# A change to a kernel

A Trainium2 kernel in raw Bass for eight cores. Each change is traced through the code before it is run; then its result is given, and at the end why.

## The reference

~~~python
import math
import jax, jax.numpy as jnp
from jax import lax
import numpy as np
D_MODEL = 1024
BATCH = 8
SEQ = 4096
DEPTH = 2
D_MIX = D_MODEL
D_A = D_MIX // 2
D_B = D_MIX - D_A
GROUP_DIM = 64
K_A = 3
K_B = 31
N_MEM = 256
N_XHEADS = 4
XHEAD_DIM = D_MODEL // N_XHEADS
D_FF = 4 * D_MODEL
D_IN = 3 * D_A + 2 * D_B
EPS = 1e-6
kernel_name = "hybrid_shortconv_conformer_memxattn"
def rms_norm(x, g):
    x32 = x.astype(jnp.float32)
    y = x32 * lax.rsqrt(jnp.mean(x32 * x32, axis=-1, keepdims=True) + EPS)
    return (y * g.astype(jnp.float32)).astype(x.dtype)
def layer_norm(x, g, b):
    x32 = x.astype(jnp.float32)
    mu = jnp.mean(x32, axis=-1, keepdims=True)
    var = jnp.mean(jnp.square(x32 - mu), axis=-1, keepdims=True)
    y = (x32 - mu) * lax.rsqrt(var + EPS)
    return (y * g.astype(jnp.float32) + b.astype(jnp.float32)).astype(x.dtype)
def causal_dwconv(x, w):
    k, c = w.shape
    return lax.conv_general_dilated(
        x, w.reshape(k, 1, c).astype(x.dtype),
        window_strides=(1,), padding=[(k - 1, 0)],
        dimension_numbers=("NWC", "WIO", "NWC"),
        feature_group_count=c)
def mixer_block(u, w_in, conv_a_w, conv_b_w, conv_b_bias, ln_b_g, ln_b_b, w_out):
    z = jnp.einsum("bsd,de->bse", u, w_in)
    b_a, c_a, h_a, v_b, g_b = jnp.split(
        z, [D_A, 2 * D_A, 3 * D_A, 3 * D_A + D_B], axis=-1)
    y_a = b_a * causal_dwconv(c_a * h_a, conv_a_w)
    glu = v_b * jax.nn.sigmoid(g_b)
    cb = causal_dwconv(glu, conv_b_w) + conv_b_bias.astype(glu.dtype)
    y_b = jax.nn.silu(layer_norm(cb, ln_b_g, ln_b_b))
    y = jnp.concatenate([y_a, y_b], axis=-1)
    return jnp.einsum("bse,ed->bsd", y, w_out)
def memory_cross_attention(q_in, m, w_q, w_kv, w_xo):
    b, s, _ = q_in.shape
    q = jnp.einsum("bsd,de->bse", q_in, w_q).reshape(b, s, N_XHEADS, XHEAD_DIM)
    kv = jnp.einsum("bmd,de->bme", m, w_kv)
    k, v = jnp.split(kv, 2, axis=-1)
    k = k.reshape(b, N_MEM, N_XHEADS, XHEAD_DIM)
    v = v.reshape(b, N_MEM, N_XHEADS, XHEAD_DIM)
    scores = jnp.einsum("bshd,bmhd->bhsm", q, k).astype(jnp.float32) * (1.0 / math.sqrt(XHEAD_DIM))
    p = jax.nn.softmax(scores, axis=-1).astype(v.dtype)
    o = jnp.einsum("bhsm,bmhd->bshd", p, v).reshape(b, s, D_MODEL)
    return jnp.einsum("bse,ed->bsd", o, w_xo)
def sqrelu_mlp(u, w_up, w_down):
    h = jnp.square(jax.nn.relu(jnp.einsum("bsd,df->bsf", u, w_up)))
    return jnp.einsum("bsf,fd->bsd", h, w_down)
def setup_inputs(seed: int = 0) -> dict:
    key = jax.random.key(seed)
    ks = jax.random.split(key, 20)
    f32 = jnp.float32
    def nrm(k, shape, scale):
        return jax.random.normal(k, shape, f32) * scale
    def gain(k, shape):
        return 1.0 + 0.02 * jax.random.normal(k, shape, f32)
    res_scale = (2.0 * DEPTH) ** -0.5
    return {
        "x": nrm(ks[0], (BATCH, SEQ, D_MODEL), 1.0),
        "mem": nrm(ks[1], (BATCH, N_MEM, D_MODEL), 1.0),
        "norm_mix_g": gain(ks[2], (DEPTH, D_MODEL)),
        "w_in": nrm(ks[3], (DEPTH, D_MODEL, D_IN), D_MODEL ** -0.5),
        "conv_a_w": nrm(ks[4], (DEPTH, K_A, D_A), K_A ** -0.5),
        "conv_b_w": nrm(ks[5], (DEPTH, K_B, D_B), K_B ** -0.5),
        "conv_b_bias": nrm(ks[6], (DEPTH, D_B), 0.02),
        "ln_b_g": gain(ks[7], (DEPTH, D_B)),
        "ln_b_b": nrm(ks[8], (DEPTH, D_B), 0.02),
        "w_out": nrm(ks[9], (DEPTH, D_MIX, D_MODEL), D_MIX ** -0.5 * res_scale),
        "norm_x_g": gain(ks[10], (DEPTH, D_MODEL)),
        "norm_mem_g": gain(ks[11], (DEPTH, D_MODEL)),
        "w_q": nrm(ks[12], (DEPTH, D_MODEL, D_MODEL), D_MODEL ** -0.5),
        "w_kv": nrm(ks[13], (DEPTH, D_MODEL, 2 * D_MODEL), D_MODEL ** -0.5),
        "w_xo": nrm(ks[14], (DEPTH, D_MODEL, D_MODEL), D_MODEL ** -0.5 * res_scale),
        "norm_ffn_g": gain(ks[15], (DEPTH, D_MODEL)),
        "w_up": nrm(ks[16], (DEPTH, D_MODEL, D_FF), D_MODEL ** -0.5),
        "w_down": nrm(ks[17], (DEPTH, D_FF, D_MODEL), D_FF ** -0.5 * res_scale),
        "final_g": gain(ks[18], (D_MODEL,)),
    }
def reference(x, mem, norm_mix_g, w_in, conv_a_w, conv_b_w, conv_b_bias, ln_b_g, ln_b_b, w_out,
              norm_x_g, norm_mem_g, w_q, w_kv, w_xo, norm_ffn_g, w_up, w_down, final_g):
    h = x
    for l in range(DEPTH):
        u = rms_norm(h, norm_mix_g[l])
        h = h + mixer_block(u, w_in[l], conv_a_w[l], conv_b_w[l], conv_b_bias[l],
                            ln_b_g[l], ln_b_b[l], w_out[l])
        q_in = rms_norm(h, norm_x_g[l])
        m = rms_norm(mem, norm_mem_g[l])
        h = h + memory_cross_attention(q_in, m, w_q[l], w_kv[l], w_xo[l])
        h = h + sqrelu_mlp(rms_norm(h, norm_ffn_g[l]), w_up[l], w_down[l])
    return rms_norm(h, final_g)
~~~

## The kernel

This version passes the check below. Parts that the changes do not touch are left out, as marked.

~~~python
from contextlib import ExitStack
from collections import deque
import numpy as np
import concourse.bass as bass
import concourse.mybir as mybir
from concourse.bass_utils import run_bass_kernel_spmd
F32 = mybir.dt.float32
BF16 = mybir.dt.bfloat16
ALU = mybir.AluOpType
AF = mybir.ActivationFunctionType
AX = mybir.AxisListType
D = 1024
SEQ = 4096
NB = 8
NMEM = 256
DEPTH = 2
T = 512
NS = 2
TT = NS * T
# ... lines 20 to 22 left out
PH = 4
TAU = T // PH
CW = NS * TAU
NM = 9
HM = NM - 1
NG = 16
RING = 10
SLOT = 2 * NM * 128
GRAN = {"sb": 512, "ps": 2048, "wbf": 1}
C_G, C_V, C_C, C_H, C_B = 0, 2, 4, 6, 8
C_OUT = 10
C_UP = 14
C_DN = 30
C_K = 46
C_VP = 50
C_QT = 54
C_XO = 58
NW_L = 62
W_CONV = 0
W_AQ = 8
W_VW = 12
NWB_L = 16
V_MIX, V_X, V_FFN, V_MEM, V_CA, V_CBB, V_LNG, V_LNB = 0, 8, 16, 24, 32, 44, 60, 76
NV_L = 92
# ... lines 47 to 50 left out
class Ref:
    __slots__ = ("ap", "space", "lo", "hi", "quads")
    def __init__(self, ap, space, lo, hi, quads=(0, 1, 2, 3)):
        self.ap, self.space, self.lo, self.hi, self.quads = ap, space, lo, hi, quads
    def grans(self):
        g = GRAN[self.space]
        if self.space != "sb":
            return [(self.space, i) for i in range(self.lo // g, (self.hi - 1) // g + 1)]
        return [(i, q) for i in range(self.lo // g, (self.hi - 1) // g + 1) for q in self.quads]
class Buf:
    def __init__(self, arena, off, nelem, dt, stride=T):
        self.off, self.n, self.dt, self.stride = off, nelem, dt, stride
# ... lines 63 to 65 left out
        self.full = w if dt == F32 else w.bitcast(BF16)
    def ref(self, ap, lo, hi, quads=(0, 1, 2, 3)):
        return Ref(ap, "sb", self.off + lo * self.esz, self.off + hi * self.esz, quads)
    def r(self, lo=0, hi=None):
        hi = self.n if hi is None else hi
        return self.ref(self.full[:, lo:hi], lo, hi)
    def c(self, j, a=0, b=None):
        b = self.stride if b is None else b
        return self.r(j * self.stride + a, j * self.stride + b)
    def r3(self, j0, j1, a=0, b=None):
        b = self.stride if b is None else b
        ap = self.full[:, j0 * self.stride:j1 * self.stride].rearrange("p (c t) -> p c t", t=self.stride)[:, :, a:b]
        return self.ref(ap, j0 * self.stride + a, (j1 - 1) * self.stride + b)
class Sched:
# ... lines 80 to 86 left out
    def _needs(self, eng, reads, writes, is_dma):
        needs = {}
        def need(tok):
            if tok is None:
                return
            sem, val, who = tok
            if needs.get(sem.name, (None, 0))[1] < val:
                needs[sem.name] = (sem, val)
# ... lines 95 to 115 left out
    def _push(self, eng, needs, emit, sem, amt):
        waits = []
        kn = self.known[eng]
        for name, (s, v) in needs.items():
            if kn.get(name, 0) < v:
                kn[name] = v
                waits.append((s, v))
        self.streams[eng].append((waits, emit, sem, amt))
# ... lines 124 to 134 left out
    def op(self, eng, emit, reads=(), writes=(), dma_sem=None):
        is_dma = dma_sem is not None
        needs, need = self._needs(eng, reads, writes, is_dma)
        sem, amt, who = (dma_sem, 16, "dma") if is_dma else (self.esem[eng], 1, eng)
        prev = self.count.get(sem.name, 0)
        if is_dma and prev > 0:
            need((sem, prev, "dma"))
        self.count[sem.name] = prev + amt
        self._push(eng, needs, emit, sem, amt)
        self._note((sem, prev + amt, who), reads, writes)
    def dma_group(self, eng, items, sem):
        prev = self.count.get(sem.name, 0)
        total = prev + 16 * len(items)
        self.count[sem.name] = total
        for emit, reads, writes in items:
            needs, need = self._needs(eng, reads, writes, True)
            if prev > 0:
                need((sem, prev, "dma"))
            self._push(eng, needs, emit, sem, 16)
        for emit, reads, writes in items:
            self._note((sem, total, "dma"), reads, writes)
    def wait_all(self, eng, sems):
        waits = [(s, self.count.get(s.name, 0)) for s in sems if self.count.get(s.name, 0) > 0]
        self.streams[eng].append((waits, None, None, 0))
    def emit(self, eng, e):
        for waits, emit, sem, amt in self.streams[eng]:
            for s, v in waits:
                e.wait_ge(s, v)
            if emit is not None:
                emit(e).then_inc(sem, amt)
class Later:
    def __init__(self, fn):
        self.fn, self.done = fn, False
# ... lines 168 to 171 left out
def build_nc(ntiles=SEQ // TT, nlayers=DEPTH):
# ... lines 173 to 180 left out
    wbf = nc.dram_tensor("wbf", [DEPTH * NWB_L, 128, SLOT], BF16, kind="Internal").ap()
# ... lines 182 to 185 left out
    with es:
        ARENA_BYTES = 207 * 1024
        arena_t = es.enter_context(nc.sbuf_tensor("arena", [128, ARENA_BYTES // 4], F32))
        arena = arena_t[:, :]
        psums = [es.enter_context(nc.psum_tensor(f"ps{i}", [128, 512], F32)) for i in range(8)]
# ... lines 191 to 197 stand in the diff
        off = [0]
        def alloc(nelem, dt, stride=T):
            esz = 4 if dt == F32 else 2
            nb = (nelem * esz + 511) // 512 * 512
            o = off[0]
            off[0] += nb
            assert o + nb <= ARENA_BYTES, (o, nb)
            return Buf(arena, o, nelem, dt, stride)
# ... lines 206 to 210 left out
        gluh = [alloc(NG * HM, BF16, HM) for _ in range(DEPTH)]
        chh = [alloc(4 * 2, F32, 2) for _ in range(DEPTH)]
        rtok = alloc(4 * NS, F32, 1)
        dummy = alloc(128, F32, 128)
# ... lines 215 to 221 stand in the diff
        accb = [alloc(T, BF16) for _ in range(NS)]
        RA = [alloc(T, F32) for _ in range(NS)]
        RB = [alloc(T, F32) for _ in range(NS)]
        RC = [alloc(T, F32) for _ in range(NS)]
# ... lines 226 to 228 left out
        glu = alloc(4 * TT, BF16, TT)
        glc = alloc(NG * (HM + CW), BF16, HM + CW)
        cb = alloc(NG * CW, F32, CW)
        chb = [alloc(T + 2 * TAU, F32, TAU) for _ in range(3)]
        cva = [alloc(T, F32) for _ in range(4)]
        ycat = alloc(8 * TT, BF16, TT)
        U1 = off[0]
        off[0] = glu.off
        ln_s = alloc(2 * CW, F32, CW)
        ln_q = alloc(2 * CW, F32, CW)
        ln_sb = alloc(2 * CW, BF16, CW)
        ln_qb = alloc(2 * CW, BF16, CW)
        ln_m = alloc(CW, F32, CW)
        ln_v = alloc(CW, F32, CW)
        assert off[0] <= glc.off
        yb = Buf(arena, glc.off, NG * CW, BF16, CW)
        off[0] = U0
        PT = alloc(8 * TT, BF16, TT)
        pn = [alloc(4 * 512, BF16, 512) for _ in range(3)]
        smalls = [alloc(8, F32, 1) for _ in range(8)]
# ... lines 249 to 251 left out
        off[0] = U0
        hid = alloc(32 * TT, BF16, TT)
        assert off[0] <= U1
        off[0] = U1
        stgA = [Buf(arena, h[0].off, 4 * 2048, BF16, 2048), stgA1]
        stgW = [Buf(arena, h[1].off, 4 * 2048, BF16, 2048), stgW1]
        off[0] = H0
# ... lines 259 to 266 left out
        off[0] = U1
        vref = vec.r()
# ... lines 269 to 277 left out
        def next_ps():
            return psref(rot("ps", range(6)))
        def next_aux():
            return psref(6 + rot("aux", range(2)))
        def sub(ps, a, b):
            return Ref(ps.ap[:, a:b], "ps", ps.lo, ps.hi)
        def tmp():
            return rot("tmp", tmps)
# ... lines 286 to 297 stand in the diff
            pending.sort(key=lambda x: x[0])
            return lz
        def drain_bg():
            while bg:
                bg.popleft()()
        seq = []
        wb_ready = set()
        def w_id(l, c):
            return ("f", l * NW_L + c)
        def b_id(l, c):
            return ("b", l * NWB_L + c)
        def setup_order(l):
            o = []
            pend_q = []
            for hd in range(4):
                o += [w_id(l, C_K + hd), w_id(l, C_VP + hd)]
                if hd > 0:
                    o += [w_id(l, C_QT + hd - 1), w_id(l, C_XO + hd - 1)]
            return o + [w_id(l, C_QT + 3), w_id(l, C_XO + 3)]
        for ti in range(ntiles):
# ... lines 318 to 326 stand in the diff
                seq += [b_id(l, W_AQ + i) for i in range(4)]
                seq += [b_id(l, W_VW + i) for i in range(4)]
                if ti == 0 and l == 0 and nlayers > 1:
                    seq += setup_order(1)
# ... lines 331 to 333 left out
        def ring_pump():
            while ring["loaded"] < min(len(seq), ring["freed"] + RING):
                i = ring["loaded"]
                kind, cid = seq[i]
                slot = slots[i % RING]
                if kind == "f":
                    S.op("pool", lambda e, o=slot.full[:, 0:2048], s=wts[cid]: e.dma_start(out=o, in_=s),
                         writes=[slot.r(0, 2048)], dma_sem=sem[f"wc{i % RING}"])
                else:
# ... lines 343 to 345 left out
                    S.op("sp", lambda e, o=slot.full[:, 0:n], s=wbf[cid][:, 0:n]: e.dma_start(out=o, in_=s),
                         reads=[Ref(None, "wbf", cid, cid + 1)], writes=[slot.r(0, n)], dma_sem=sem[f"w{i % RING}"])
                ring["loaded"] += 1
        def ring_get(key):
            p = ring["pos"]
            assert seq[p] == key, (p, seq[p], key)
            ring_pump()
            assert ring["loaded"] > p
            ring["pos"] = p + 1
            return slots[p % RING]
        def ring_free(n):
            ring["freed"] += n
            assert ring["freed"] <= ring["pos"]
            ring_pump()
        def wb_store(cid, src):
            n = src.ap.shape[1]
            S.op("sp", lambda e, o=wbf[cid][:, 0:n], s=src.ap: e.dma_start(out=o, in_=s),
                 reads=[src], writes=[Ref(None, "wbf", cid, cid + 1)], dma_sem=sem[f"st{rot('st', range(2))}"])
            wb_ready.add(cid)
        def mm(ps, pairs, reads, first=True, last=True):
            def emit(e, ps=ps, pairs=pairs):
                n = len(pairs)
                ins = None
                for i, (l_, r_) in enumerate(pairs):
                    ins = e.matmul(ps.ap, lhsT=l_, rhs=r_, start=(first and i == 0), stop=(last and i == n - 1))
                return ins
            S.op("pe", emit, reads=reads, writes=[ps])
        def act(out, in_, func, scale=1.0, bias=None, extra_reads=(), accum=None):
            def emit(e):
                kw = {"out": out.ap, "in_": in_.ap, "func": func, "scale": scale}
                if bias is not None:
                    kw["bias"] = bias
                if accum is not None:
                    kw["accum_out"] = accum.ap
                return e.activation(**kw)
            S.op("act", emit, reads=[in_] + list(extra_reads), writes=[out] + ([accum] if accum is not None else []))
        def tt(eng, out, a, b, op):
            S.op(eng, lambda e: e.tensor_tensor(out=out.ap, in0=a.ap, in1=b.ap, op=op), reads=[a, b], writes=[out])
        def ts(eng, out, a, s1, s2, op0, op1=None, extra_reads=()):
            def emit(e):
                if op1 is None:
                    return e.tensor_scalar(out=out.ap, in0=a.ap, scalar1=s1, scalar2=None, op0=op0)
                return e.tensor_scalar(out=out.ap, in0=a.ap, scalar1=s1, scalar2=s2, op0=op0, op1=op1)
            S.op(eng, emit, reads=[a] + list(extra_reads), writes=[out])
        def stt(eng, out, a, s, b, op0, op1, extra_reads=()):
            S.op(eng, lambda e: e.scalar_tensor_tensor(out=out.ap, in0=a.ap, scalar=s, in1=b.ap, op0=op0, op1=op1),
                 reads=[a, b] + list(extra_reads), writes=[out])
        def copy(eng, out, a):
            S.op(eng, lambda e: e.tensor_copy(out=out.ap, in_=a.ap), reads=[a], writes=[out])
        def memset(eng, out, val):
            S.op(eng, lambda e: e.memset(out.ap, val), writes=[out])
        def vcol(c):
            return vec.full[:, c:c + 1]
        def touch(func):
# ... lines 400 to 427 stand in the diff
                act(base.r(), ps, AF.Ln, scale=1.0 / D, bias=eps_ref.ap, extra_reads=[eps_ref])
                if r2 is not None:
                    act(r2.r(), base.r(), AF.Exp, scale=-1.0)
# ... lines 431 to 437 stand in the diff
                       [self.accb.r(), ones.r()])
# ... lines 439 to 450 stand in the diff
                sl = [ring_get(keys[2 * ci]), ring_get(keys[2 * ci + 1])]
# ... lines 452 to 475 stand in the diff
            return out
        S.op("sp", lambda e: e.dma_start(out=vec.full, in_=vecs), writes=[vec.r()], dma_sem=sem["misc"])
        S.op("sp", lambda e: e.dma_start(out=cstf.full, in_=cst), writes=[cstf.r()], dma_sem=sem["st0"])
        S.op("sp", lambda e: e.dma_start(out=tapb.full, in_=taps), writes=[tapb.r()], dma_sem=sem["st1"])
        def stage_load(ti, c):
            t0 = ti * TT
            b = xst[c % 2]
            S.op("sp", lambda e: e.dma_start(out=b.full, in_=xT3[:, c, t0:t0 + TT]), writes=[b.r()], dma_sem=sem[f"xs{c % 2}"])
# ... lines 484 to 491 stand in the diff
                S.op("sp", lambda e, s=s: e.dma_start(out=h[s].r3(0, 8).ap, in_=xT3[:, :, t0 + s * T:t0 + (s + 1) * T]),
                     writes=[h[s].r()], dma_sem=sem[f"xh{s}"])
        def conv_build(l, i):
            stage = cstage[i % 2]
# ... lines 496 to 500 left out
            S.op("dve", lambda e: e.tensor_tensor(out=st3, in0=e3, in1=w3_, op=ALU.mult),
                 reads=[cstf.r(), tapb.r()], writes=[stage.r()])
# ... lines 503 to 509 left out
        for l in range(DEPTH):
            memset("dve", gluh[l].r(), 0.0)
            memset("dve", chh[l].r(), 0.0)
        copy("dve", identb.r(), cstf.r(0, 128))
        copy("dve", bones.r(), cstf.r(128, 256))
# ... lines 515 to 520 stand in the diff
        S.op("sp", lambda e: e.dma_start(out=memf.r3(0, 8).ap, in_=memT3), writes=[memf.r()], dma_sem=sem["misc"])
        for i in range(8):
            conv_build(0, i)
        def mem_prep():
            ps = next_aux()
            for c in range(8):
                sq = rot("sq", sqs)
                act(sq.r(0, NMEM), memf.c(c), AF.Square)
                S.op("pe", lambda e, c=c, sq=sq: e.matmul(ps.ap[:, 0:NMEM], lhsT=ones.full, rhs=sq.full[:, 0:NMEM],
                                                          start=(c == 0), stop=(c == 7)),
                     reads=[ones.r(), sq.r()], writes=[ps])
            act(rmem.r(), sub(ps, 0, NMEM), AF.Ln, scale=1.0 / D, bias=eps_ref.ap, extra_reads=[eps_ref])
            act(rmem.r(), rmem.r(), AF.Exp, scale=-0.5)
            for l in range(nlayers):
# ... lines 535 to 540 stand in the diff
                    slot = ring_get(w_id(l, w + hd))
                    w3 = wk(slot, 256)
                    ps = next_ps()
# ... lines 544 to 549 left out
            def prod(hd):
                b = kvt[hd % 2]
                slot = ring_get(w_id(l, C_QT + hd))
# ... lines 553 to 597 left out
        def mixer(l, ti, lz, bgwork):
            vb = l * NV_L
            touched = [False]
            for jp in range(2):
                sg = ring_get(w_id(l, C_G + jp))
                sv = ring_get(w_id(l, C_V + jp))
                for s in range(NS):
                    for jj in range(2):
                        j = 2 * jp + jj
                        psg = grp(sg, jj, xg, s)
                        lz[s].run()
# ... lines 609 to 636 stand in the diff
                        psc = grp(sc, jj, xg, s)
                        t = tmp()
# ... lines 639 to 662 stand in the diff
                for gg in range(2):
                    g = 2 * cc + gg
                    g0 = g * glc.stride
                    mm(sub(ps, gg * CW, (gg + 1) * CW),
                       [(slot.full[:, (gg * NM + m) * 128:(gg * NM + m + 1) * 128], glc.full[:, g0 + HM - m:g0 + HM - m + CW]) for m in range(NM)],
# ... lines 668 to 687 stand in the diff
                       [bones.r(), b.r()])
                ts("dve", ln_m.r(), sub(ps, 0, CW), 1.0 / 512, None, ALU.mult)
                tt("dve", ln_v.r(), ln_m.r(), ln_m.r(), ALU.mult)
                stt("dve", ln_v.r(), sub(ps, CW, 2 * CW), 1.0 / 512, ln_v.r(), ALU.mult, ALU.subtract)
                ts("dve", ln_v.r(), ln_v.r(), 0.0, None, ALU.max)
# ... lines 693 to 721 stand in the diff
            keys = [b_id(l, W_AQ + i) for i in range(4)]
            pnr = {}
            def scores(hp, s, sl):
                P = pn[(hp * NS + s) % 3]
                pnr[(hp, s)] = P
                for tb in range(4):
# ... lines 728 to 734 left out
                    mx, nb, sm, ri = [smalls[i].r(2 * z, 2 * z + 2) for z in range(4)]
                    rs = rtok.full[:, s * 4 + tb:s * 4 + tb + 1]
                    p3 = Ref(ps.ap.rearrange("p (h m) -> p h m", m=NMEM), "ps", ps.lo, ps.hi)
# ... lines 738 to 752 stand in the diff
                    for tb in range(4):
                        mm(sub(ps, tb * 128, (tb + 1) * 128),
                           [(P.full[:, tb * 512 + hm * 128:tb * 512 + (hm + 1) * 128], identb.full)],
# ... lines 756 to 767 left out
            trans(0, 0)
            trans(0, 1)
            scores(1, 1, sl1)
# ... lines 771 to 809 stand in the diff
                for s in range(NS):
                    for j in range(4):
                        ps = grp(sl[j // 2], j % 2, xg, s)
# ... lines 813 to 816 left out
        def ffn_down(l, lz, gnext, fin):
            rm = [Rms(acc[s], accb[s]) for s in range(NS)]
            out = [None] * NS
            for m in range(8):
                sl = [ring_get(w_id(l, C_DN + 2 * m)), ring_get(w_id(l, C_DN + 2 * m + 1))]
                for s in range(NS):
                    ps = next_ps()
                    for q in range(4):
                        w3 = wk(sl[q // 2], 128)
                        mm(ps, [(w3[:, k % 16, :], hid.full[:, k * TT + s * T:k * TT + (s + 1) * T]) for k in range(8 * q, 8 * q + 8)],
                           [sl[q // 2].r(0, 2048)] + [hid.c(k, s * T, (s + 1) * T) for k in range(8 * q, 8 * q + 8)],
# ... lines 828 to 837 stand in the diff
            return out
        def final_store(ti, s):
            t0 = ti * TT + s * T
            S.op("sp", lambda e: e.dma_start(out=outT3[:, :, t0:t0 + T], in_=h[s].r3(0, 8).ap),
                 reads=[h[s].r()], dma_sem=sem[f"o{s}"])
            if ti + 1 < ntiles:
                n0 = (ti + 1) * TT + s * T
                S.op("sp", lambda e: e.dma_start(out=h[s].r3(0, 8).ap, in_=xT3[:, :, n0:n0 + T]),
                     writes=[h[s].r()], dma_sem=sem[f"xh{s}"])
        def final_apply(ti, s):
            def one(c):
                stt("dve", h[s].c(c), h[s].c(c), vcol(V_FINAL + c), RC[s].r(), ALU.mult, ALU.mult, extra_reads=[vref])
            for c in range(8):
# ... lines 851 to 872 stand in the diff
                if not last:
                    lz = ffn_down(l, lz, (l + 1) * NV_L + V_MIX, lambda s, r: r.chan(RA[s], RB[s]))
                else:
# ... lines 876 to 894 left out
                    def fin(s, r, ti=ti):
                        r.chan(RC[s], None)
                        final_apply(ti, s)
# ... lines 898 to 906 left out
        S.wait_all("sp", [sem["o0"], sem["o1"]])
# ... lines 908 to 1001 left out
    out, _ = run(inputs)
    return out.astype(np.float32)
~~~

## The check

Each version is built for the chip and then run in the instruction-level simulator with its race detector on. The run must end, and the outputs must be finite and agree with the reference within bounds. A version can fail by a data race, a semaphore race, a deadlock, NaN or inf, wrong values, a read of memory that it has not written, or a refusal by the build. The simulator fills memory that was never written with NaN and refuses most reads of bytes that still belong to an earlier tile. The race detector takes semaphore waits and drains, with what follows from them, as order. Queue order serves between TensorE's matmuls and transposes, except in the row-tile case below; on another engine it does not order a compute instruction's write after an earlier compute instruction's read, whatever the distance. It also counts as data races, when nothing orders them, two engines on one PSUM bank and 32-partition quadrant, reads included; two matmuls from different row tiles of one tiling mode into one bank and quadrant; and two Pool instructions in which different Q7 cores both read or both write the same 16 partitions, the cores being counted from each operand's start partition. A wait on an engine's compute instruction covers its earlier compute instructions. Most reads of SBUF or PSUM bytes last written under another tensor's name are refused, padding included.

## Change 1, to the kernel above

~~~diff
--- before.py
+++ after.py
@@ -191,7 +191,7 @@
         sem = {}
         names = ["pe", "act", "dve", "pool", "spq", "misc", "xs0", "xs1", "xh0", "xh1", "o0", "o1", "st0", "st1"]
         names += [f"w{i}" for i in range(RING)] + [f"wc{i}" for i in range(RING)]
-        names += [f"si{i}" for i in range(4)] + [f"so{i}" for i in range(4)]
+        names += [f"{n}{i}{j}" for n in ("si", "so") for i in range(4) for j in range(2)]
         for n in names:
             sem[n] = es.enter_context(nc.semaphore(n))
         S = Sched({"pe": sem["pe"], "act": sem["act"], "dve": sem["dve"], "pool": sem["pool"], "sp": sem["spq"]})
@@ -215,7 +215,7 @@
         xg = alloc(8 * TT, BF16, TT)
         H0 = off[0]
         h = [alloc(8 * T, F32) for _ in range(NS)]
-        tmps = [alloc(T, F32) for _ in range(5)]
+        tmps = [alloc(T, F32) for _ in range(6)]
         SQ0 = off[0]
         sqs = [alloc(T, BF16) for _ in range(4)]
         acc = [alloc(T, F32) for _ in range(NS)]
@@ -286,12 +286,26 @@
         pending = []
         bg = deque()
         tick_no = [0]
+        tasks = []
+        def step(task):
+            try:
+                next(task)
+                return True
+            except StopIteration:
+                return False
         def tick():
             tick_no[0] += 1
+            tasks[:] = [t for t in tasks if step(t)]
             while pending and pending[0][0] <= tick_no[0]:
                 pending.pop(0)[1].run()
             if bg:
                 bg.popleft()()
+        def spawn(task):
+            if step(task):
+                tasks.append(task)
+        def finish_tasks():
+            while tasks:
+                tasks[:] = [t for t in tasks if step(t)]
         def later(n, fn):
             lz = Later(fn)
             pending.append((tick_no[0] + n, lz))
@@ -318,9 +332,9 @@
             for l in range(nlayers):
                 for jp in range(2):
                     seq += [w_id(l, C_G + jp), w_id(l, C_V + jp)]
-                seq += [w_id(l, C_C), w_id(l, C_H), w_id(l, C_B)]
+                seq += [w_id(l, C_C), w_id(l, C_H)]
                 seq += [b_id(l, W_CONV + i) for i in range(8)]
-                seq += [w_id(l, C_C + 1), w_id(l, C_H + 1), w_id(l, C_B + 1)]
+                seq += [w_id(l, C_B), w_id(l, C_C + 1), w_id(l, C_H + 1), w_id(l, C_B + 1)]
                 if ti == 0 and l == 0:
                     seq += setup_order(0)
                 seq += [w_id(l, C_OUT + i) for i in range(4)]
@@ -400,28 +414,46 @@
             c = 1 + rot("touch", range(127))
             S.op("act", lambda e, c=c: e.activation(out=dummy.full[:, c:c + 1], in_=dummy.full[:, 0:1], func=func),
                  reads=[dummy.r(0, 1)], writes=[])
+        def phased(b, k, s):
+            ap = b.full[:, k * TT:(k + 1) * TT].rearrange("p (q s t) -> p q s t", q=PH, s=NS)[:, :, s, :]
+            return b.ref(ap, k * TT + s * TAU, (k + 1) * TT - (NS - 1 - s) * TAU)
+        def p4(b):
+            return b.ref(b.full.rearrange("p (q t) -> p q t", q=PH), 0, T)
+        def part(b, k, s):
+            return b.c(k, s * T, (s + 1) * T)
         def wk(slot, n):
             return slot.full[:, 0:2048].rearrange("p (k c) -> p k c", c=n)
-        def grp(slot, jj, src, s):
+        def grp(slot, jj, src, s, view=part):
             ps = next_ps()
             w3 = wk(slot, 256)
-            mm(ps, [(w3[:, k, jj * 128:(jj + 1) * 128], src.full[:, k * TT + s * T:k * TT + (s + 1) * T]) for k in range(8)],
-               [slot.r(0, 2048)] + [src.c(k, s * T, (s + 1) * T) for k in range(8)])
+            rs = [view(src, k, s) for k in range(8)]
+            mm(ps, [(w3[:, k, jj * 128:(jj + 1) * 128], rs[k].ap) for k in range(8)], [slot.r(0, 2048)] + rs)
             tick()
             return ps
         class Rms:
             def __init__(self, acc_, accb_):
-                self.n, self.acc, self.accb = 0, acc_, accb_
-            def add(self, src):
+                self.n, self.done, self.acc, self.accb = 0, 0, acc_, accb_
+            def add(self, src, *more):
                 self.n += 1
-                if self.n == 1:
+                n = self.n
+                if n == 1:
                     act(self.acc.r(), src, AF.Square)
+                    for f in more:
+                        f()
                     return
                 sq = rot("sq", sqs)
                 act(sq.r(), src, AF.Square)
-                tt("dve", (self.acc if self.n < 8 else self.accb).r(), self.acc.r(), sq.r(), ALU.add)
+                for f in more:
+                    f()
+                yield
+                tt("dve", (self.acc if n < 8 else self.accb).r(), self.acc.r(), sq.r(), ALU.add)
+                self.done += 1
+            def settle(self):
+                while self.done < 7:
+                    assert tasks
+                    tasks[:] = [t for t in tasks if step(t)]
             def chan(self, r1=None, r2=None):
-                assert self.n == 8
+                self.settle()
                 ps = next_aux()
                 mm(ps, [(ones.full, self.accb.full)], [ones.r(), self.accb.r()])
                 base = r1 if r1 is not None else r2
@@ -431,7 +463,7 @@
                 if r1 is not None:
                     act(r1.r(), base.r(), AF.Exp, scale=-0.5)
             def tok(self, s):
-                assert self.n == 8
+                self.settle()
                 ps = next_aux()
                 for tb in range(4):
                     mm(sub(ps, tb, tb + 1), [(self.accb.full[:, tb * 128:(tb + 1) * 128], ones.full[:, 0:1])],
@@ -439,12 +471,19 @@
                 o = rtok.r(4 * s, 4 * s + 4)
                 act(o, sub(ps, 0, 4), AF.Ln, scale=256.0 / D, bias=epsq_ref.ap, extra_reads=[epsq_ref])
                 act(o, o, AF.Exp, scale=-0.5)
-        def resid_tail(s, m, gnext, rms):
+        def resid_task(s, m, ps, gnext, rms, scale=None):
             hm = h[s].c(m)
-            rms.add(hm)
-            if gnext is not None:
-                act(xg.c(m, s * T, (s + 1) * T), hm, AF.Copy, scale=vcol(gnext + m), extra_reads=[vref])
-        def resid_a(keys, src, gnext, fin):
+            if scale is None:
+                tt("dve", hm, hm, ps, ALU.add)
+            else:
+                t = tmp()
+                tt("dve", t.r(), ps, scale.r(), ALU.mult)
+                tt("dve", hm, hm, t.r(), ALU.add)
+            def to_xg():
+                if gnext is not None:
+                    act(xg.c(m, s * T, (s + 1) * T), hm, AF.Copy, scale=vcol(gnext + m), extra_reads=[vref])
+            yield from rms.add(hm, to_xg)
+        def resid_a(keys, src, gnext, fin, view=part, between=None):
             rm = [Rms(acc[s], accb[s]) for s in range(NS)]
             out = [None] * NS
             for ci in range(2):
@@ -452,24 +491,24 @@
                 for s in range(NS):
                     if ci == 0:
                         pss = [next_ps() for _ in range(4)]
+                        rs = [view(src, k, s) for k in range(8)]
                         for kh in range(2):
-                            def emit(e, kh=kh, s=s, sl=sl, pss=pss):
+                            def emit(e, kh=kh, rs=rs, sl=sl, pss=pss):
                                 ins = None
                                 for k in range(4 * kh, 4 * kh + 4):
                                     for j in range(4):
                                         ins = e.matmul(pss[j].ap, lhsT=wk(sl[j // 2], 256)[:, k, (j % 2) * 128:(j % 2 + 1) * 128],
-                                                       rhs=src.full[:, k * TT + s * T:k * TT + (s + 1) * T],
-                                                       start=(k == 0), stop=(k == 7))
+                                                       rhs=rs[k].ap, start=(k == 0), stop=(k == 7))
                                 return ins
-                            S.op("pe", emit, reads=[sl[0].r(0, 2048), sl[1].r(0, 2048)] +
-                                 [src.c(k, s * T, (s + 1) * T) for k in range(4 * kh, 4 * kh + 4)], writes=pss)
+                            S.op("pe", emit, reads=[sl[0].r(0, 2048), sl[1].r(0, 2048)] + rs[4 * kh:4 * kh + 4], writes=pss)
                             tick()
                             tick()
                     for j in range(4):
                         m = ci * 4 + j
-                        ps = pss[j] if ci == 0 else grp(sl[j // 2], j % 2, src, s)
-                        tt("dve", h[s].c(m), h[s].c(m), ps, ALU.add)
-                        resid_tail(s, m, gnext, rm[s])
+                        ps = pss[j] if ci == 0 else grp(sl[j // 2], j % 2, src, s, view)
+                        spawn(resid_task(s, m, ps, gnext, rm[s]))
+                    if ci == 0 and s == 0 and between is not None:
+                        between()
                     if ci == 1:
                         out[s] = later(4, lambda s=s: fin(s, rm[s]))
                 ring_free(2)
@@ -484,8 +523,8 @@
         def stage_use(c, rm):
             for s in range(NS):
                 src = xst[c % 2].c(s)
-                rm[s].add(src)
-                act(xg.c(c, s * T, (s + 1) * T), src, AF.Copy, scale=vcol(V_MIX + c), extra_reads=[vref])
+                spawn(rm[s].add(src, lambda s=s, src=src: act(xg.c(c, s * T, (s + 1) * T), src, AF.Copy, scale=vcol(V_MIX + c),
+                                                              extra_reads=[vref])))
         def load_h(ti):
             t0 = ti * TT
             for s in range(NS):
@@ -515,6 +554,7 @@
         ring_pump()
         for c in range(8):
             stage_use(c, rm0)
+            finish_tasks()
             if c + 2 < 8:
                 stage_load(0, c + 2)
         first_lz = [later(1, lambda s=s: rm0[s].chan(RA[s], RB[s])) for s in range(NS)]
@@ -535,6 +575,7 @@
                 for c in range(8):
                     stt("dve", memn[l].c(c), memf.c(c), vcol(l * NV_L + V_MEM + c), rmem.r(), ALU.mult, ALU.mult, extra_reads=[vref])
         def setup(l):
+            finish_tasks()
             stA, stW = stgA[l], stgW[l]
             def kv(hd):
                 for w, which in ((C_K, 0), (C_VP, 1)):
@@ -609,28 +650,39 @@
                         t = tmp()
                         tt("dve", t.r(), psg, RA[s].r(), ALU.mult)
                         act(t.r(), t.r(), AF.Sigmoid)
-                        tt("pool", t.r(), t.r(), RA[s].r(), ALU.mult)
                         psv = grp(sv, jj, xg, s)
-                        tt("dve", glu.c(j, s * T, (s + 1) * T), psv, t.r(), ALU.mult)
+                        tv = tmp()
+                        tt("dve", tv.r(), psv, RA[s].r(), ALU.mult)
+                        tt("pool", phased(glu, j, s), p4(tv), p4(t), ALU.mult)
                 ring_free(2)
             touch(AF.Ln)
             copy("pool", glc.r3(0, NG, 0, HM), gluh[l].r3(0, NG))
             for a in range(4):
-                items = []
-                for q in range(PH):
-                    src = glu.full[a * 32:(a + 1) * 32, :].rearrange("p (j s q t) -> p j s q t", j=4, s=NS, q=PH)[:, :, :, q, :]
-                    for s in range(NS):
+                for half, eng in enumerate(("sp", "pool")):
+                    items = []
+                    for q in (2 * half, 2 * half + 1):
+                        i_ = glu.full[a * 32:(a + 1) * 32, :].rearrange("p (j q t) -> p j q t", j=4, q=PH)[:, :, q, :]
                         o = glc.full[q * 32:(q + 1) * 32, 4 * a * glc.stride:(4 * a + 4) * glc.stride]
-                        o = o.rearrange("p (g t) -> p g t", t=glc.stride)[:, :, HM + s * TAU:HM + (s + 1) * TAU]
-                        items.append((lambda e, o=o, i=src[:, :, s, :]: e.dma_start(out=o, in_=i),
+                        o = o.rearrange("p (g t) -> p g t", t=glc.stride)[:, :, HM:HM + CW]
+                        items.append((lambda e, o=o, i_=i_: e.dma_start(out=o, in_=i_),
                                       [glu.ref(None, 0, 4 * TT, (a,))],
                                       [glc.ref(None, 4 * a * glc.stride, (4 * a + 4) * glc.stride, (q,))]))
-                S.dma_group("sp", items, sem[f"si{a}"])
+                    S.dma_group(eng, items, sem[f"si{a}{half}"])
             wa = vb + V_CA
-            def chb_part(jp):
+            def conv_a(s, j, c, cv):
+                copy("pool", c.r3(0, 2, 1, TAU), c.r3(4, 6, 0, TAU - 1))
+                hh = chh[l].r(2 * j, 2 * j + 2)
+                h3 = Ref(hh.ap.unsqueeze(2), "sb", hh.lo, hh.hi)
+                copy("pool", c.r3(0, 2, 0, 1), h3)
+                copy("pool", h3, c.r3(4, 6, TAU - 1, TAU))
+                act(cv.r(), c.r(2 * TAU, 2 * TAU + T), AF.Copy, scale=vcol(wa + 2 * 4 + j), extra_reads=[vref])
+                yield
+                yield
+                stt("dve", cv.r(), c.r(TAU, TAU + T), vcol(wa + 4 + j), cv.r(), ALU.mult, ALU.add, extra_reads=[vref])
+                stt("dve", cv.r(), c.r(0, T), vcol(wa + j), cv.r(), ALU.mult, ALU.add, extra_reads=[vref])
+            def ch_part(jp):
                 sc = ring_get(w_id(l, C_C + jp))
                 sh = ring_get(w_id(l, C_H + jp))
-                sb_ = ring_get(w_id(l, C_B + jp))
                 for s in range(NS):
                     for jj in range(2):
                         j = 2 * jp + jj
@@ -639,24 +691,34 @@
                         tt("dve", t.r(), psc, RB[s].r(), ALU.mult)
                         psh = grp(sh, jj, xg, s)
                         c = rot("chb", chb)
-                        cv = cva[s * 2 + jj]
                         tt("dve", c.r(2 * TAU, 2 * TAU + T), psh, t.r(), ALU.mult)
-                        copy("pool", c.r3(0, 2, 1, TAU), c.r3(4, 6, 0, TAU - 1))
-                        hh = chh[l].r(2 * j, 2 * j + 2)
-                        h3 = Ref(hh.ap.unsqueeze(2), "sb", hh.lo, hh.hi)
-                        copy("pool", c.r3(0, 2, 0, 1), h3)
-                        copy("pool", h3, c.r3(4, 6, TAU - 1, TAU))
-                        act(cv.r(), c.r(2 * TAU, 2 * TAU + T), AF.Copy, scale=vcol(wa + 2 * 4 + j), extra_reads=[vref])
-                        stt("dve", cv.r(), c.r(TAU, TAU + T), vcol(wa + 4 + j), cv.r(), ALU.mult, ALU.add, extra_reads=[vref])
-                        stt("dve", cv.r(), c.r(0, T), vcol(wa + j), cv.r(), ALU.mult, ALU.add, extra_reads=[vref])
-                        tt("pool", cv.r(), cv.r(), RA[s].r(), ALU.mult)
+                        spawn(conv_a(s, j, c, cva[s * 2 + jj]))
+                ring_free(2)
+            def b_part(jp):
+                sb_ = ring_get(w_id(l, C_B + jp))
                 for s in range(NS):
                     for jj in range(2):
                         j = 2 * jp + jj
                         psb = grp(sb_, jj, xg, s)
-                        tt("dve", ycat.c(j, s * T, (s + 1) * T), psb, cva[s * 2 + jj].r(), ALU.mult)
-                ring_free(3)
-            chb_part(0)
+                        t = tmp()
+                        tt("dve", t.r(), psb, RA[s].r(), ALU.mult)
+                        tt("pool", phased(ycat, j, s), p4(t), p4(cva[s * 2 + jj]), ALU.mult)
+                ring_free(1)
+            def conv_evac(cc, ps):
+                for gg in range(2):
+                    g = 2 * cc + gg
+                    act(cb.c(g), sub(ps, gg * CW, (gg + 1) * CW), AF.Identity, bias=vcol(vb + V_CBB + g), extra_reads=[vref])
+                pair = cb.r(2 * cc * CW, (2 * cc + 2) * CW)
+                sq = ln_q if cc == 0 else tmp()
+                act(sq.r(), pair, AF.Square)
+                yield
+                if cc == 1:
+                    tt("dve", ln_s.r(), cb.r(0, 2 * CW), pair, ALU.add)
+                elif cc > 1:
+                    tt("dve", (ln_sb if cc == 7 else ln_s).r(), ln_s.r(), pair, ALU.add)
+                if cc > 0:
+                    tt("dve", (ln_qb if cc == 7 else ln_q).r(), ln_q.r(), sq.r(), ALU.add)
+            ch_part(0)
             for cc in range(8):
                 slot = ring_get(b_id(l, W_CONV + cc))
                 ps = next_ps()
@@ -668,20 +730,25 @@
                        [slot.r(), glc.c(g)])
                 tick()
                 ring_free(1)
-                for gg in range(2):
-                    g = 2 * cc + gg
-                    act(cb.c(g), sub(ps, gg * CW, (gg + 1) * CW), AF.Identity, bias=vcol(vb + V_CBB + g), extra_reads=[vref])
-                pair = cb.r(2 * cc * CW, (2 * cc + 2) * CW)
-                sq = ln_q if cc == 0 else tmp()
-                act(sq.r(), pair, AF.Square)
-                if cc == 1:
-                    tt("dve", ln_s.r(), cb.r(0, 2 * CW), pair, ALU.add)
-                elif cc > 1:
-                    tt("dve", (ln_sb if cc == 7 else ln_s).r(), ln_s.r(), pair, ALU.add)
-                if cc > 0:
-                    tt("dve", (ln_qb if cc == 7 else ln_q).r(), ln_q.r(), sq.r(), ALU.add)
+                spawn(conv_evac(cc, ps))
             copy("pool", gluh[l].r3(0, NG), glc.r3(0, NG, CW, CW + HM))
-            def ln_stats():
+            def bc(b):
+                return Ref(b.full.unsqueeze(1).to_broadcast([128, 4, CW]), "sb", b.off, b.off + CW * 4)
+            def silu_out(a):
+                for g in range(4 * a, 4 * a + 4):
+                    act(yb.c(g), cb.c(g), AF.Silu, scale=vcol(vb + V_LNG + g), bias=vcol(vb + V_LNB + g), extra_reads=[vref])
+                for half, eng in enumerate(("sp", "pool")):
+                    items = []
+                    for q in (2 * half, 2 * half + 1):
+                        i_ = yb.full[q * 32:(q + 1) * 32, 4 * a * CW:(4 * a + 4) * CW].rearrange("p (g t) -> p g t", t=CW)
+                        o = ycat.full[a * 32:(a + 1) * 32, 4 * TT:8 * TT].rearrange("p (j q t) -> p j q t", j=4, q=PH)[:, :, q, :]
+                        items.append((lambda e, o=o, i_=i_: e.dma_start(out=o, in_=i_),
+                                      [yb.ref(None, 4 * a * CW, (4 * a + 4) * CW, (q,))],
+                                      [ycat.ref(None, 4 * TT, 8 * TT, (a,))]))
+                    S.dma_group(eng, items, sem[f"so{a}{half}"])
+            def ln_task():
+                yield
+                yield
                 ps = next_aux()
                 for i, b in enumerate((ln_sb, ln_qb)):
                     mm(sub(ps, i * CW, (i + 1) * CW), [(bones.full, b.full[:, 0:CW]), (bones.full, b.full[:, CW:2 * CW])],
@@ -693,29 +760,22 @@
                 act(ln_v.r(), ln_v.r(), AF.Ln, scale=1.0, bias=eps_ref.ap, extra_reads=[eps_ref])
                 act(ln_v.r(), ln_v.r(), AF.Exp, scale=-0.5)
                 touch(AF.Silu)
-            def ln_apply(a):
-                blk = cb.r3(4 * a, 4 * a + 4)
-                def bc(b):
-                    return Ref(b.full.unsqueeze(1).to_broadcast([128, 4, CW]), "sb", b.off, b.off + CW * 4)
-                tt("dve", blk, blk, bc(ln_m), ALU.subtract)
-                tt("dve", blk, blk, bc(ln_v), ALU.mult)
-                for g in range(4 * a, 4 * a + 4):
-                    act(yb.c(g), cb.c(g), AF.Silu, scale=vcol(vb + V_LNG + g), bias=vcol(vb + V_LNB + g), extra_reads=[vref])
-                items = []
-                for q in range(PH):
-                    for s in range(NS):
-                        i_ = yb.full[q * 32:(q + 1) * 32, 4 * a * CW:(4 * a + 4) * CW].rearrange("p (g s t) -> p g s t", s=NS, t=TAU)[:, :, s, :]
-                        o = ycat.full[a * 32:(a + 1) * 32, 4 * TT:8 * TT].rearrange("p (j s q t) -> p j s q t", j=4, s=NS, q=PH)[:, :, s, q, :]
-                        items.append((lambda e, o=o, i_=i_: e.dma_start(out=o, in_=i_),
-                                      [yb.ref(None, 4 * a * CW, (4 * a + 4) * CW, (q,))],
-                                      [ycat.ref(None, 4 * TT, 8 * TT, (a,))]))
-                S.dma_group("sp", items, sem[f"so{a}"])
-                if a == 3:
-                    touch(AF.Ln)
-            bg.append(ln_stats)
-            for a in range(4):
-                bg.append(lambda a=a: ln_apply(a))
-            chb_part(1)
+                yield
+                for a in range(5):
+                    if a < 4:
+                        blk = cb.r3(4 * a, 4 * a + 4)
+                        tt("dve", blk, blk, bc(ln_m), ALU.subtract)
+                        tt("pool" if a % 2 else "dve", blk, blk, bc(ln_v), ALU.mult)
+                    if a > 0:
+                        silu_out(a - 1)
+                    yield
+                    yield
+                touch(AF.Ln)
+            spawn(ln_task())
+            b_part(0)
+            ch_part(1)
+            b_part(1)
+            finish_tasks()
             drain_bg()
             bgwork()
         def attention(l, lz):
@@ -738,15 +798,19 @@
                     S.op("dve", lambda e, o=mx.ap, i_=p3.ap: e.tensor_reduce(out=o, in_=i_, axis=AX.X, op=ALU.max),
                          reads=[p3], writes=[mx])
                     ts("dve", nb, mx, rs, -1.0, ALU.mult, ALU.mult, extra_reads=[rtok.r()])
-                    t = tmp()
-                    for hh in range(2):
-                        act(t.r(hh * NMEM, (hh + 1) * NMEM), sub(ps, hh * NMEM, (hh + 1) * NMEM), AF.Exp, scale=rs,
-                            bias=nb.ap[:, hh:hh + 1], extra_reads=[rtok.r(), nb], accum=smalls[i].r(4 + hh, 5 + hh))
-                    S.op("dve", lambda e, o=ri.ap, i_=sm.ap: e.reciprocal(out=o, in_=i_), reads=[sm], writes=[ri])
-                    for hh in range(2):
-                        ts("dve", P.c(tb, hh * NMEM, (hh + 1) * NMEM), t.r(hh * NMEM, (hh + 1) * NMEM), ri.ap[:, hh:hh + 1], None,
-                           ALU.mult, extra_reads=[ri])
+                    spawn(soft(ps, i, rs, nb, sm, ri, P, tb))
+            def soft(ps, i, rs, nb, sm, ri, P, tb):
+                t = tmp()
+                for hh in range(2):
+                    act(t.r(hh * NMEM, (hh + 1) * NMEM), sub(ps, hh * NMEM, (hh + 1) * NMEM), AF.Exp, scale=rs,
+                        bias=nb.ap[:, hh:hh + 1], extra_reads=[rtok.r(), nb], accum=smalls[i].r(4 + hh, 5 + hh))
+                yield
+                S.op("dve", lambda e, o=ri.ap, i_=sm.ap: e.reciprocal(out=o, in_=i_), reads=[sm], writes=[ri])
+                for hh in range(2):
+                    ts("pool" if hh else "dve", P.c(tb, hh * NMEM, (hh + 1) * NMEM), t.r(hh * NMEM, (hh + 1) * NMEM),
+                       ri.ap[:, hh:hh + 1], None, ALU.mult, extra_reads=[ri])
             def trans(hp, s):
+                finish_tasks()
                 P = pnr[(hp, s)]
                 for hm in range(4):
                     ps = next_ps()
@@ -771,39 +835,6 @@
             ring_free(2)
             trans(1, 0)
             return lambda: trans(1, 1)
-        def resid_xo(l, last_trans, gnext, fin):
-            keys = [b_id(l, W_VW + i) for i in range(4)]
-            rm = [Rms(acc[s], accb[s]) for s in range(NS)]
-            out = [None] * NS
-            for ci in range(2):
-                sl = [ring_get(keys[2 * ci]), ring_get(keys[2 * ci + 1])]
-                for s in range(NS):
-                    if ci == 0:
-                        pss = [next_ps() for _ in range(4)]
-                        for kh in range(2):
-                            def emit(e, kh=kh, s=s, sl=sl, pss=pss):
-                                ins = None
-                                for k in range(4 * kh, 4 * kh + 4):
-                                    for j in range(4):
-                                        ins = e.matmul(pss[j].ap, lhsT=wk(sl[j // 2], 256)[:, k, (j % 2) * 128:(j % 2 + 1) * 128],
-                                                       rhs=PT.full[:, k * TT + s * T:k * TT + (s + 1) * T],
-                                                       start=(k == 0), stop=(k == 7))
-                                return ins
-                            S.op("pe", emit, reads=[sl[0].r(0, 2048), sl[1].r(0, 2048)] +
-                                 [PT.c(k, s * T, (s + 1) * T) for k in range(4 * kh, 4 * kh + 4)], writes=pss)
-                            tick()
-                            tick()
-                    for j in range(4):
-                        m = ci * 4 + j
-                        ps = pss[j] if ci == 0 else grp(sl[j // 2], j % 2, PT, s)
-                        tt("dve", h[s].c(m), h[s].c(m), ps, ALU.add)
-                        resid_tail(s, m, gnext, rm[s])
-                    if ci == 0 and s == 0:
-                        last_trans()
-                    if ci == 1:
-                        out[s] = later(4, lambda s=s: fin(s, rm[s]))
-                ring_free(2)
-            return out
         def ffn_up(l):
             for cc in range(8):
                 sl = [ring_get(w_id(l, C_UP + 2 * cc)), ring_get(w_id(l, C_UP + 2 * cc + 1))]
@@ -828,10 +859,7 @@
                            first=(q == 0), last=(q == 3))
                         tick()
                     lz[s].run()
-                    t = tmp()
-                    tt("dve", t.r(), ps, RC[s].r(), ALU.mult)
-                    tt("dve", h[s].c(m), h[s].c(m), t.r(), ALU.add)
-                    resid_tail(s, m, gnext, rm[s])
+                    spawn(resid_task(s, m, ps, gnext, rm[s], RC[s]))
                     if m == 7:
                         out[s] = later(4, lambda s=s: fin(s, rm[s]))
                 ring_free(2)
@@ -851,22 +879,24 @@
                 bg.append(lambda c=c: one(c))
             bg.append(lambda: final_store(ti, s))
         lz = first_lz
-        mem_prep()
         for ti in range(ntiles):
             for l in range(nlayers):
                 last = l == nlayers - 1
                 vb = l * NV_L
                 def early(ti=ti, l=l):
                     if ti == 0 and l == 0:
+                        mem_prep()
                         setup(0)
                         load_h(0)
                 if ti == 0 and l == 0 and nlayers > 1:
                     for i in range(8):
                         bg.append(lambda i=i: conv_build(1, i))
+                        for _ in range(2):
+                            bg.append(lambda: None)
                 mixer(l, ti, lz, early)
-                lz = resid_a([w_id(l, C_OUT + i) for i in range(4)], ycat, vb + V_X, lambda s, r: r.tok(s))
+                lz = resid_a([w_id(l, C_OUT + i) for i in range(4)], ycat, vb + V_X, lambda s, r: r.tok(s), phased)
                 lt = attention(l, lz)
-                lz = resid_xo(l, lt, vb + V_FFN, lambda s, r: r.chan(None, RC[s]))
+                lz = resid_a([b_id(l, W_VW + i) for i in range(4)], PT, vb + V_FFN, lambda s, r: r.chan(None, RC[s]), between=lt)
                 if ti == 0 and l == 0 and nlayers > 1:
                     setup(1)
                 ffn_up(l)
~~~

### Trace

1. Hunks in order.
- Semaphores: `si{i}`/`so{i}` (8) become `si{i}{j}`/`so{i}{j}` (16).
- `tmps` 5 to 6, +2048 bytes.
- `tasks`, `step`, `spawn`, `finish_tasks`; `tick` steps tasks first.
- `seq`: `C_B` moves behind the eight conv slots.
- `phased`, `p4`, `part`; `grp` takes a view.
- `Rms.add` is a generator holding `sq` over a yield; `settle`.
- `resid_task`; `resid_a` takes `view` and `between`; `resid_xo` is removed.
- Prologue and `setup` call `finish_tasks`.
- Mixer: `glu` written phase-major by Pool; scatter DMAs split over SP and Pool; `conv_a`, `ch_part`, `b_part`, `conv_evac`, `ln_task`.
- Attention: `soft` deferred, second head scaled on Pool.
- `mem_prep` moves into `early`, after mixer(0); conv builds are spaced.

2. Semaphores: 14 + 20 + 16 = 50, below the 256 on the core, of which some are reserved. Each group adds 32, and `need((sem, prev, "dma"))` makes both items wait for the previous total. Consumers wait for the new total, so no intermediate count is used. Every wait names an already recorded increment, so the recorded order is acyclic across engines, Pool DMAs included.

3. Ring order. Code: `ch_part(0)` gets C_C, C_H; eight W_CONV; `b_part(0)` gets C_B; `ch_part(1)` gets C_C+1, C_H+1; `b_part(1)` gets C_B+1. The new `seq` lists exactly that. Frees are 2, 1×8, 1, 2, 1 = 14 against 14 gets. Closed.

4. Layout. `phased(glu, j, s)` puts (q,t) at j·1024 + q·256 + s·128 + t. The DMA for q takes columns q·256 to q·256+255 of each j, [32, 4, 256], into `HM:HM+CW` = 8:264. The old code put s at HM + s·128: the same bytes. Reference ranges are 0..896 for s=0 and 128..1024 for s=1, covering each access. For `ycat`, the lower half is written through `phased` and the upper by "(j q t)" with t=256 from `yb`, whose row is already (s,t). `resid_a(..., phased)` reads [4,128] pieces in (q,t) order, giving the old column order q·128+t in the PSUM bank. 512 columns, one bank. Closed.

5. Do the split DMAs lose a dependency? `ycat` quadrant a is now named as written by both halves. The second is recorded after the first, so the write-after-write need chains it. The two halves of the `glu` read carry different semaphores; how `_note` keeps several readers is in left-out lines, as is how `_needs` treats a Pool DMA reading Pool-written bytes. `_needs` receives `is_dma=True` for the latter. Nothing printed shows a drop.

6. Are deferred reads recorded after their buffer has been handed out again? Dependencies follow recording order, so this would give wrong values.
- `sqs` has four. In `resid_a`, ci=0, s=0: four spawns without a tick, but n=1 returns before taking one, so three are held. The s=1 group first ticks four times, which completes them, then holds three. In ci=1 each `grp` ticks before each spawn. A background `stage_use` adds two inside a tick, after tasks are stepped; one resid task follows: three held.
- Prologue: `finish_tasks()` follows each `stage_use`; two held.
- `conv_evac` takes one tmp; the next `tick()` performs its adds before another call. After cc=7, the tick in `b_part(0)`'s first `grp` precedes `tmp()`.
- `soft` holds a tmp until the next tick. Whether each tb ticks stands in left-out lines 728 to 734; `trans` finishes all tasks.

7. `conv_a`: spawned at its first yield; the next pair's `psc` tick moves it to the second, the `psh` tick records both `stt`. That is before `chb` is taken again, with three buffers. `cva[0]` is read in `b_part(0)` many ticks later. In `b_part(1)`, `cva[3]`, the last spawned, is read at the fourth `grp`. `ch_part(1)` rewrites `cva` only after `b_part(0)` recorded its reads. `chh` is read then rewritten inside one step. Closed.

8. Accumulation order: tasks are stepped in list order, so adds n=2..8 stay ordered, and `done` reaches 7 exactly. `settle` runs outside any executing generator. No task calls `settle`, so "generator already executing" cannot arise. n=1 writes `acc` immediately, after the former user's `chan`/`tok` was settled.

9. `ln_task`: first tick completes `conv_evac(7)`, listed earlier, and brings `ln_task` to its second yield; the second tick records the statistics after `ln_sb` and `ln_qb` exist. `ln_*` sums to 2048·2 + 1024·4 = 8192, exactly `glu`. `yb` (8192) overlays `glc` (8448) after the `gluh` copy is recorded. `finish_tasks()` ends the mixer, before PT and `pn` overlay these bytes.

10. Engine legality: the new Pool operations take `p4(tv)`, `p4(t)`, `p4(cva[s * 2 + jj])`, `cb`, `bc(ln_v)`, tmp and `ri`, all SBUF; the PSUM reads of `psv` and `psb` stay on DVE. That meets the Trainium skill's rule that GpSimd cannot touch PSUM. The Pool-issued DMAs move bf16 to bf16 between SBUF places.

11. `resid_a(..., between=lt)` on PT: s=0 reads only s=0 columns, then `trans(1,1)` writes s=1 before the s=1 view is read. `pn[0]` is reused by (1,1) after `trans(0,0)`. `part` gives the old slices. Closed.

12. `mem_prep` after mixer(0): do `memf` bytes survive? The DMA into `memf` is recorded in the prologue. Its allocation is in left-out lines 259 to 266, which follow `off[0] = H0`. If it lies in `h`, 32768 bytes, nothing in mixer(0) writes its bytes: `load_h(0)` and `setup(0)` come after `mem_prep` in `early`. If that overlay reaches beyond `h` into `tmps`, mixer(0) would overwrite it. `SQ0`, taken after `tmps`, leaves this possible. A rough sum of `memf` 8192 and two conv stages of 4608 is 17408, leaving 15360 for the constants. The printed lines do not decide it.

13. Spaced builds: 24 background items, popped one a tick and emptied at the latest by `drain_bg()` before `bgwork()`, so layer 1's conv slots are stored before `setup(0)` overwrites `h`. The arena total cannot be formed; growth is 2048 bytes.

14. Weighing: no printed line yields a fault. The riskiest new access is the late read of `memf`, supported by `mem_prep()` standing before `setup(0)` and `load_h(0)`, with its placement unseen. Next are the held `sq` and tmp buffers, closed by the tick order. A pass is the forecast, with wrong values as the main alternative.

Verdict before the run: it passes the check (chance of passing: 69 in 100).

### Result

The version passed the check. It also gave the right result on a Trainium2 chip.

## Why change 1 passed

A near version gave wrong values:

~~~text
output 0 (8, 4096, 1024): relative error 2.438e-02 (under 2e-2 is asked for); farthest at (4, 515, 647): 1.42047917842865 for 0.9899444580078125
~~~

From that version to this one:

~~~diff
--- before.py
+++ after.py
@@ -576,4 +576,5 @@
                     stt("dve", memn[l].c(c), memf.c(c), vcol(l * NV_L + V_MEM + c), rmem.r(), ALU.mult, ALU.mult, extra_reads=[vref])
         def setup(l):
+            finish_tasks()
             stA, stW = stgA[l], stgW[l]
             def kv(hd):
~~~

The riskiest point is `setup(1)`, called right after the second `resid_a`. For s=1, m=7 that routine runs `spawn(resid_task(...))`. The task records its Square into `sq` and stops at `yield`; the add for n = 8, the seventh and last `tt("dve", ...)` of that `Rms`, reading `acc` and `sq`, is not recorded, and no `grp` follows to tick it.

The code decides: `Sched` derives dependencies from recording order, so a write recorded by `setup(1)` over those bytes would come before the postponed read, properly ordered but with wrong data. `finish_tasks()` at the head of `setup` records that add first. `accb` then holds the full sum for `chan(None, RC[s])`. For `setup(0)` the mixer's own `finish_tasks()` has already emptied the list.

The near version lacks only that line. Its farthest element is token 515, in columns 512 to 1023: tile 0, s=1, exactly the half whose last task is open, in the only tile that runs `setup`. It reports finite values off by 2.438e-02 and no race, which fits a wrong FFN scale.

Which bytes are reused is likely `sq` or `acc`, since the body of `setup` and its overlays are left out; the message names no buffer. The passing version was also right on a chip; the near version's chip behaviour is not run.

The trace in hindsight. The forecast was right. Step 14 decided it, resting on step 6's tick argument. At least one step is false. Step 14: the "held `sq` and tmp buffers, closed by the tick order". After `resid_a`'s last spawn no tick precedes `setup(1)`; `finish_tasks()` in `setup` records the add. Step 6 examined `resid_a`, the prologue, `conv_evac` and `soft`, but not this entry; step 1 had listed the call.

Step 12 (place of `memf`), step 5 (`_note`), step 6 (ticks in `scores`) and step 13 (arena total) rested on left-out lines. The pass shows that the build fits the arena and that the late read of `memf` gives right values here.

To carry over. When work is postponed into generators under a scheduler that orders by recording, check every routine entered with tasks still open, especially one that reuses memory after the last spawn, and find the line that empties the list first.
